# A change to a kernel

A Trainium2 kernel in raw Bass. Each change is traced through the code before it is run; then its result is given, and at the end why.

## The inputs

From the reference program:

~~~python
D_MODEL = 1024
BATCH = 1
SEQ = 256
DEPTH = 2
N_MIXERS = 2
EPS = 1e-6
BLOCK = 128
RET_HEADS = D_MODEL // 256
RET_DK = 256
RET_DV = 2 * RET_DK
RET_QK = RET_HEADS * RET_DK
RET_V = RET_HEADS * RET_DV
RET_IN = 2 * RET_QK + 2 * RET_V
ROPE_BASE = 10000.0
SB_HEADS = D_MODEL // 64
SB_DH = 64
SB_IN = 3 * SB_HEADS * SB_DH
D_FF = 2816
CONV_W = 3
DEPTH_2 = 1
D_MIX = D_MODEL
D_MLSTM = D_MIX // 2
D_MOBA = D_MIX - D_MLSTM
MLSTM_HEADS = 4
MLSTM_HEAD_DIM = D_MLSTM // MLSTM_HEADS
MLSTM_CHUNK = 64
CONV_WIDTH = 4
MOBA_HEADS = 8
MOBA_HEAD_DIM = D_MOBA // MOBA_HEADS
MOBA_BLOCK = 256
MOBA_TOPK = 3
MOBA_Q_CHUNK = 32
N_GROUPS = 4
EXPERTS_PER_GROUP = 8
N_EXPERTS = N_GROUPS * EXPERTS_PER_GROUP
EXPERT_TOPK = 2
D_EXPERT = 512
MOE_ROW_BLOCK = 256
IN_COLS = 4 * D_MLSTM + 2 * MLSTM_HEADS + 3 * D_MOBA
_drawn_inputs = setup_inputs
def setup_inputs(seed=0):
    out = dict(first_inputs(seed))
    for name, value in second_inputs(seed + 1).items():
        if name != "x":
            out[name + "_2"] = value
    return out
def setup_inputs(seed=0):
    import zlib
    import numpy as np
    out = dict(_drawn_inputs(seed))
    spreads = {}
    factors = {'sb_norm': 3.939,
     'b_ada_2': 3.206,
     'g_norm1_2': 8.0,
     'b_conv_2': 128.002,
     'g_mlstm_head_2': 8.0,
     'g_norm2_2': 4.693,
     'b_router_group_2': 64.0,
     'b_router_expert_2': 8.0,
     'g_final_2': 20.82}
    for name, (base, spread) in spreads.items():
        noise = np.random.default_rng([zlib.crc32(name.encode()), seed]).standard_normal(out[name].shape)
        drawn = base * np.exp(spread * noise) if base else spread * noise
        out[name] = __import__('jax').numpy.asarray(drawn.astype(out[name].dtype))
    for name, factor in factors.items():
        out[name] = (out[name] * factor).astype(out[name].dtype)
    return out
~~~

## The kernel

This version passes the check below. Parts that the changes do not touch are left out, as marked.

~~~python
from contextlib import ExitStack
import numpy as np
import concourse.bass as bass
from concourse import mybir
P = 128
D = 1024
T = 256
NT = T // P
KD = D // P
C = 512
EPS = 1e-6
RH, RDK, RDV = 4, 256, 512
RV = RH * RDV
SH, SDH = 16, 64
FF = 2816
FP = FF // P
LH, LDH = 4, 128
MH, MDH = 8, 64
# ... lines 19 to 24 left out
TRI = 3 * P
# ... lines 26 to 28 left out
I32 = mybir.dt.int32
U32 = mybir.dt.uint32
ALU = mybir.AluOpType
ACT = mybir.ActivationFunctionType
# ... lines 33 to 39 stand in the diff
NCONST = _at
NKEPT = CONST["iota"][1]
SMALL = {}
_at = 0
for _name, _n in (("ret_norm", KD), ("sb_norm", KD), ("ffn_norm", 2 * KD), ("g1", KD), ("g2", KD), ("c", KD),
# ... lines 45 to 48 left out
NSMALL = _at
def shape_constants():
    i = np.arange(P)
    s, t = i[:, None], i[None, :]
    out = np.zeros((P, NCONST), np.float32)
    def put(name, value):
        a, b = CONST[name]
# ... lines 56 to 62 stand in the diff
    decay = np.zeros((P, RH, TRI))
    for h in range(RH):
        log_g = np.log(1.0 - 2.0 ** (-5.0 - h))
        diag = np.where(s <= t, np.exp((t - s) * log_g), 0.0)
        decay[:, h] = np.concatenate([diag, np.exp((t - s + P) * log_g), diag], 1) * RDK ** -0.5
# ... lines 68 to 74 left out
def rows(w):
    return w.rearrange("(k p) n -> p k n", p=P)
def weight_plan(A):
    units = []
    def wide(phase, slot, w, c0):
        units.append((phase, slot, [((0, KD), (0, C), rows(w)[:, :, c0:c0 + C])]))
# ... lines 81 to 91 left out
    for u in range(4):
        wide("ret_qk", u % 2, A["ret_w_in"][0], u * C)
    for u in range(8):
        wide("ret_vg", u % 2, A["ret_w_in"][0], (4 + u) * C)
    for u, s in enumerate((2, 0, 1, 2)):
# ... lines 97 to 106 stand in the diff
    ffn_down(1, (2, 0, 1, 2, 0, 1))
    gates = 4 * LH * LDH
    for c0, s in zip((0, C, gates + 8, gates + 8 + C, 2 * C, 3 * C, gates + 8 + 2 * C), (2, 0, 1, 2, 0, 1, 2)):
        wide("mix_in", s, A["w_in_2"][0], c0)
# ... lines 111 to 113 left out
class Link:
    def __init__(self, eng, sem):
        self.eng, self.sem, self.n, self.off = eng, sem, 0, None
    def __call__(self, ins):
        ins.then_inc(self.sem, 1)
        self.n += 1
        self.eng.wait_ge(self.sem, self.n if self.off is None else self.off + self.n)
    def enter(self, i, per):
        self.start, self.per, self.off = self.n, per, i * per
    def leave(self, trips):
        assert self.n - self.start == self.per, (self.n - self.start, self.per)
        self.n, self.off = self.start + trips * self.per, None
def build(nc, A, out):
    units = weight_plan(A)
# ... lines 128 to 130 left out
    halves, count, n_halves = {}, {}, 0
    for phase, ns in phases.items():
        tail = units[ns[-1]][2][0][1]
        halves[phase], count[phase] = n_halves, 2 * len(ns) - (1 if tail == 2 else 0)
        n_halves += count[phase]
    PROJECTIONS = ("ret_out", "down0", "sb_out", "down1", "mix_out")
    holder, before = [None] * 6, []
# ... lines 138 to 140 left out
    with ExitStack() as ctx:
        def sb(name, shape, dt=F32):
            return ctx.enter_context(nc.sbuf_tensor(name, shape, dt))
        names = set()
        def sem(name):
            assert name not in names
            names.add(name)
            return ctx.enter_context(nc.semaphore(name))
        ring = [sb(f"ring{s}", [P, KD * C]) for s in range(3)]
        x = sb("x", [P, NT, D])
        xn = sb("xn", [P, NT, D])
        hT = sb("hT", [P, KD, T])
        const = sb("const", [P, NKEPT])
        small = sb("small", [P, NSMALL])
        stat = sb("stat", [P, 64])
        credit = sb("credit", [P, 8])
# ... lines 157 to 162 left out
        with ExitStack() as moved:
            moved.enter_context(nc.sbuf_tensor("pad0", [P, 1152], F32))
            selT = moved.enter_context(nc.sbuf_tensor("selection_turned", [P, T], F32R))
# ... lines 166 to 171 stand in the diff
            hTl = split.enter_context(nc.sbuf_tensor("h_low", [P, KD, T], F32R))
            w_hi = [split.enter_context(nc.sbuf_tensor(f"w_high{i}", [P, KD, T], F32R)) for i in range(2)]
            w_lo = [split.enter_context(nc.sbuf_tensor(f"w_low{i}", [P, KD, T], F32R)) for i in range(2)]
        ring += [sb(f"ring{s}", [P, KD * C]) for s in range(3, 6)]
        wide = [r[:, :].rearrange("p (k n) -> p k n", k=KD) for r in ring]
        tall = [r[:, :].rearrange("p (k n) -> p k n", k=4) for r in ring]
        def carve(start, *dims):
            n = int(np.prod(dims))
            assert start + n <= ARENA, (start, dims)
            v = arena[:, start:start + n]
            if len(dims) == 2:
                v = v.rearrange("p (a b) -> p a b", a=dims[0])
            if len(dims) == 3:
                v = v.rearrange("p (a b c) -> p a b c", a=dims[0], b=dims[1])
            return v
        ps = ctx.enter_context(nc.psum_tensor("ps", [P, 8, C], F32))
        def k_(name):
            a, b = CONST[name]
            return const[:, a:b] if b <= NKEPT else arena[:, ARENA - NCONST + a:ARENA - NCONST + b]
# ... lines 191 to 197 stand in the diff
        tables_in = sem("tables_in")
        x_in, ident_in, const_in, small_in, row_in = [sem("x_in0"), sem("x_in1")], sem("ident_in"), sem("const_in"), sem("small_in"), sem("row_in")
        out_done, first_in, out_ready = sem("out_done"), sem("first_in"), sem("out_ready")
        x_new = sem("x_new")
        dve_chain, act_chain, over_chain = sem("dve_chain"), sem("act_chain"), sem("over_chain")
        norm_ss, norm_ms, norm_sd, norm_xn = sem("norm_ss"), sem("norm_ms"), sem("norm_sd"), sem("norm_xn")
        norm_tr, norm_ha, norm_hv = sem("norm_tr"), sem("norm_ha"), sem("norm_hv")
        norm_hi, norm_lo = sem("norm_high"), sem("norm_low")
        hi_done, lo_done, wide_mm = sem("hi_done"), sem("lo_done"), sem("wide_mm")
        src_hi, src_lo, tile0_mm = sem("src_high"), sem("src_low"), sem("tile0_mm")
# ... lines 208 to 302 left out
        def tiles_normed(pe, r, k):
            pe.wait_ge(norm_lo, 4 * N_TR[r] + k // 2 + 1)
# ... lines 305 to 330 left out
        def split_high(act, phase, h, i=None, per=0):
            n, m = phases[phase][h // 2], halves[phase] + h
            slot, off = units[n][1], (0 if i is None else i * (per // 4 * 16 * len(units[n][2])))
            if phase == "ret_qk" and h == 0:
                act.wait_ge(first_in, 16)
            else:
                act.wait_ge(ring_in[slot], off + arrivals(n))
            if m >= 2:
                act.wait_ge(wide_mm, (m - 1) if i is None else i * per + (m - 1))
            for raw, (hi,) in pieces(phase, slot, h, (w_hi[m % 2],)):
                nc.scalar.activation(hi, raw, ACT.Copy).then_inc(hi_done, 1)
        def split_low(dve, phase, h, i=None, per=0, eng=nc.vector):
            n, m = phases[phase][h // 2], halves[phase] + h
            slot = units[n][1]
            for c, (raw, (hi, lo)) in enumerate(pieces(phase, slot, h, (w_hi[m % 2], w_lo[m % 2]))):
                dve.wait_ge(hi_done, (2 * m + c + 1) if i is None else i * (2 * per) + (2 * m + c + 1))
                last = eng.tensor_tensor(lo, raw, hi.bitcast(F32), ALU.subtract)
            last.then_inc(lo_done, 1)
        def src_count(phase, h):
            return sum(count[p] for p in PROJECTIONS[:PROJECTIONS.index(phase)]) + h
        def src_high(act, phase, src, h, ready):
            act.wait_ge(*ready(h))
            ks = slice(2 * (h % 4), 2 * (h % 4) + 2)
            nc.scalar.activation(hTh[:, ks, :], src[:, 2 * h:2 * h + 2, :], ACT.Copy).then_inc(src_hi, 1)
        def src_low(dve, phase, src, h):
            dve.wait_ge(src_hi, src_count(phase, h) + 1)
            ks = slice(2 * (h % 4), 2 * (h % 4) + 2)
            nc.vector.tensor_tensor(hTl[:, ks, :], src[:, 2 * h:2 * h + 2, :], hTh[:, ks, :].bitcast(F32),
                                    ALU.subtract).then_inc(src_lo, 1)
        def project_act(act, phase, src, ready, done=0, between=None):
            n = count[phase]
            wide_done(act, halves[phase])
            for h in range(done, min(4, n)):
                src_high(act, phase, src, h, ready)
            for h in range(n):
                if h + 2 < n:
                    wide_done(act, halves[phase] + h + 1)
                    split_high(act, phase, h + 2)
                if h + 4 < n:
                    src_high(act, phase, src, h + 4, ready)
                if between is not None:
                    between(h)
        def project_dve(dve, phase, src, between=None, done=0):
            n = count[phase]
            for h in range(done, min(4, n)):
                src_low(dve, phase, src, h)
            for h in range(n):
                if h + 2 < n:
                    split_low(dve, phase, h + 2)
                if h + 4 < n:
                    src_low(dve, phase, src, h + 4)
                if between is not None:
                    between(h)
        def wide_done(eng, n, i=None, per=0):
            eng.wait_ge(wide_mm, n if i is None else i * per + n)
        def split_ready(pe, phase, h, i=None, per=0):
# ... lines 387 to 394 stand in the diff
                        tiles_normed(nc.tensor, r, k)
                    hi, lo = w_hi[buf][:, k, f * P:(f + 1) * P], w_lo[buf][:, k, f * P:(f + 1) * P]
                    nc.tensor.matmul(o, hi, hTh[:, k, :], start=(k == 0), stop=False)
# ... lines 398 to 409 stand in the diff
                    last = nc.tensor.matmul(o, lo, wh[:, r, :], start=False, stop=(k == KD - 1))
            return last
        def project(pe, phase, between=None):
            n = count[phase]
            for h in range(n):
                if between is not None:
                    between(h)
                buf = split_ready(pe, phase, h)
                pe.wait_ge(src_lo, src_count(phase, h) + 1)
                w = [b[:, :, :].rearrange("p k n -> p (k n)") for b in (w_hi[buf], w_lo[buf])]
                for t in range(NT):
                    for kc in range(2):
                        first, end = (h == 0 and kc == 0), (h == n - 1 and kc == 1)
                        hi, lo = (s[:, 2 * (h % 4) + kc, t * P:(t + 1) * P] for s in (hTh, hTl))
                        for a, b, c in ((hi, 0, 0), (hi, 1, 1), (lo, 0, 2)):
                            for half in range(2):
                                cols = slice(kc * D + half * C, kc * D + (half + 1) * C)
                                last = nc.tensor.matmul(ps[:, 4 + 2 * t + half, :], a, w[b][:, cols],
                                                        start=(first and c == 0), stop=(end and c == 2))
                    if h == n - 1 and t == 0:
                        last.then_inc(tile0_mm, 1)
                last.then_inc(wide_mm, 1)
# ... lines 432 to 460 left out
        r_s, r_d, r_o, r_sq, r_ms, r_sd, r_y, r_t, r_ta, r_tv = (
            sem("r_" + n) for n in ("scores", "decayed", "o", "squares", "means", "roots", "y", "turned",
# ... lines 463 to 466 left out
        ada_acc = carve(8704, 12 * C)
# ... lines 468 to 470 left out
        up_id, up_cv, up_free, up_si, up_h = (
            sem("up_" + n) for n in ("identity", "convolved", "free", "silu", "h"))
        ada_in = [sem("ada_in0"), sem("ada_in1")]
        perm_in = sem("perm_in")
# ... lines 475 to 496 stand in the diff
        om = carve(5128, NT, C)
        va = carve(6152, NT, C)
        hm = carve(7176, NT, C)
        mixT = xn[:, :, :].rearrange("p a (b t) -> p (a b) t", t=T)
# ... lines 501 to 577 left out
        def _(sp):
# ... lines 579 to 614 left out
            def last_downs(r):
                N = TILES * (r + 1) - 2
# ... lines 617 to 621 left out
                for e in range(2):
                    dst, src, done = expert_tile(N + e)
                    sp.dma_start(dst[:, 2:4, :], src[:, 2:4, :]).then_inc(done, 16)
            for N in range(NS):
# ... lines 626 to 632 left out
                dst, src, done = expert_tile(N)
# ... lines 634 to 653 left out
        def _(pool):
# ... lines 655 to 668 left out
            pool.wait_ge(wide_mm, 2)
# ... lines 670 to 672 left out
            with pool.Fori(1, NB) as nb:
                for kh in range(2):
                    pool.wait_ge(ada_used, nb * 2 + (kh - 1))
                    ada_load(nb, kh)
            pool.wait_ge(ada_used, 2 * NB)
            pool.wait_ge(ada_ms, 2)
            for m in range(4):
                pool.dma_start(modr[:, m * KD:(m + 1) * KD],
                               msum[32 * m:32 * m + 1, :].rearrange("a (p k) -> a p k", p=P)).then_inc(mods_in, 16)
# ... lines 682 to 701 stand in the diff
            pool.dma_start(bg[0:LH, 0:1], A["b_gates_2"][0:1, 0:LH].rearrange("a h -> h a")).then_inc(mix_small, 16)
            pool.dma_start(bg[0:LH, 1:2], A["b_gates_2"][0:1, LH:2 * LH].rearrange("a h -> h a")).then_inc(mix_small, 16)
            pool.dma_start(ghead, A["g_mlstm_head_2"][0:1, :].broadcast_to([P, C])).then_inc(mix_small, 16)
            pool.dma_start(sel4[0:LH, :, :].rearrange("p a b -> p (a b)"), A["sel4"]).then_inc(mix_small, 16)
# ... lines 706 to 708 left out
            pool.wait_ge(lo_done, halves["mix_out"])
# ... lines 710 to 712 left out
            pool.dma_start(wr[:, :, 0:NG], A["w_router_group_2"][0].rearrange("(p k) n -> p k n", p=P)).then_inc(r_in, 16)
            pool.dma_start(wr[:, :, NG:], A["w_router_expert_2"][0].rearrange("(p k) n -> p k n", p=P)).then_inc(r_in, 16)
# ... lines 715 to 717 left out
        def _(pe):
            pe.wait_ge(ident_in, 16)
            norm_pe(pe, 0)
            with pe.Fori(0, 2) as i:
                for h in range(4):
                    buf = split_ready(pe, "ret_qk", h, i, 4)
                    pe.wait_ge(rqk_free, i * 4 + (h + 1))
                    by_feature(h, buf, None if h else 0).then_inc(wide_mm, 1)
            with pe.Fori(0, 4) as i:
                for b in range(2):
                    pe.wait_ge(rvg_fa, i * 2 + (b + 1))
                    pe.wait_ge(rvg_fv, i * 2 + (b + 1))
                    for c in range(2):
                        buf = split_ready(pe, "ret_vg", 2 * b + c, i, 4)
# ... lines 732 to 782 left out
            def ffn(l):
                with pe.Fori(0, 5) as i:
                    for h in range(4):
                        buf = split_ready(pe, f"up{l}", h, i, 4)
                        pe.wait_ge(up_free, i * 4 + ((FP + 4) * l + h + 1))
                        by_feature(h, buf, None if h else 2 * l + 1).then_inc(wide_mm, 1)
                        if l == 0:
                            pe.wait_ge(ada_in[h % 2], i * 32 + (16 * (h // 2) + 16))
                            if h % 2 == 0:
                                pe.wait_ge(ada_ev, i * 2 + (h // 2 + 1))
                            ada_part(4 + h // 2, h % 2)
                for h in (20, 21):
                    buf = split_ready(pe, f"up{l}", h)
                    pe.wait_ge(up_free, (FP + 4) * l + h + 1)
                    by_feature(h % 4, buf).then_inc(wide_mm, 1)
                    if l == 0:
                        pe.wait_ge(ada_in[h % 2], 16 * (NB - 1))
                        if h % 2 == 0:
                            pe.wait_ge(ada_ev, NB - 1)
                        ada_part(4, h % 2)
                def last_ada(h):
                    if h == 0:
                        pe.wait_ge(ada_ev, 2 + NB - 1)
                        pe.wait_ge(up_free, 4 + 20)
                        for half in range(2):
                            for m, q in enumerate((0, 1, 3, 4)):
                                last = nc.tensor.matmul(ps[32 * m:32 * (m + 1), 2 + half, :], ones[:, 0:32],
                                                        ada_acc[:, q * D + half * C:q * D + (half + 1) * C],
                                                        start=True, stop=True)
# ... lines 812 to 821 left out
            pe.wait_ge(const_in, 16)
            ffn(0)
            pe.wait_ge(ada_ev, 2 + NB)
            pe.wait_ge(x_new, update(1))
            for g, q in enumerate((2, 5)):
                for half in range(2):
                    last = nc.tensor.matmul(ps[:, 4 + 2 * g + half, :], ones,
                                            ada_acc[:, q * D + half * C:q * D + (half + 1) * C],
# ... lines 830 to 898 stand in the diff
            normed_whole(pe, 5)
            pe.wait_ge(mix_small, 80)
            for g in range(2):
# ... lines 902 to 906 left out
            for h in range(MIX):
                buf = split_ready(pe, "mix_in", h)
# ... lines 909 to 1115 left out
        def _(act):
# ... lines 1117 to 1156 left out
            for h in range(RH):
                ret_squares(h)
                if h >= 1:
                    ret_copy(h - 1)
                if h < 2:
                    split_high(act, "ret_out", h)
            ret_copy(RH - 1)
            project_act(act, "ret_out", yT, yT_ready)
            def ffn(l):
                def pair(b, j, off, split):
                    n = off + (2 * b + j)
                    w0, b0 = SMALL["conv_w"][0], SMALL["conv_b"][0]
                    act.wait_ge(wide_mm, off + (halves[f"up{l}"] + 2 * b + j + 1))
                    if split is not None:
                        split_high(act, f"up{l}", 2 * b + j + 2, split, 8)
                    elif b < 2:
                        split_high(act, f"up{l}", off + 2 * b + j + 2)
                    else:
                        if j == 1:
                            src_high(act, f"down{l}", hff, 0, hff_ready(l))
                        split_high(act, f"down{l}", j)
                        if j == 1:
                            src_high(act, f"down{l}", hff, 1, hff_ready(l))
                    for gv in range(2):
                        at = (l * 2 + gv) * FP
                        last = nc.scalar.activation(
                            cv[:, j, gv * T:(gv + 1) * T], ps[:, (2 * b + j) % 4, gv * T:(gv + 1) * T], ACT.Identity,
                            scale=small[:, bass.ds(n * 3 + (w0 + at * 3 + 2), 1)],
                            bias=small[:, bass.ds(n + (b0 + at), 1)])
                    last.then_inc(up_id, 1)
                    act.wait_ge(up_cv, off + (FP * l + 2 * b + j + 1))
                    nc.scalar.activation(cv[:, j, 0:T], cv[:, j, 0:T], ACT.Silu).then_inc(up_si, 1)
                    if l == 0 and j == 1:
                        act.wait_ge(ada_used, off + (2 * b + 2))
                        nc.scalar.activation(ada_acc[:, bass.ds(off * (C // 2) + b * C, C)], ps[:, 4 + b % 2, :], ACT.Copy)\
                            .then_inc(ada_ev, 1)
                if l == 0:
                    nc.scalar.activation(credit[:, 5:6], small[:, 0:1], ACT.Copy).then_inc(ada_ev, 2)
                with act.Fori(0, 2) as i:
                    nc.scalar.activation(credit[:, 7:8], small[:, 0:1], ACT.Silu)
                    for b in range(4):
                        for j in range(2):
# ... lines 1199 to 1202 left out
                def ada_rest(h):
                    if h == 1:
# ... lines 1205 to 1208 left out
                        nc.scalar.activation(msum[64:128, :].rearrange("p (h n) -> p h n", h=2), ps[64:128, 2:4, :],
                                             ACT.Copy).then_inc(ada_ms, 1)
                    if h == 6:
                        act.wait_ge(ada_used, 2 * NB)
                        nc.scalar.activation(ada_acc[:, (NB - 1) * C:NB * C], ps[:, 0, :], ACT.Copy).then_inc(ada_ev, 1)
                project_act(act, f"down{l}", hff, hff_ready(l), 2, None if l else ada_rest)
            split_high(act, "up0", 0)
            norm_act(act, 1)
# ... lines 1217 to 1264 stand in the diff
            split_high(act, "up1", 1)
            ffn(1)
            split_high(act, "mix_in", 0)
# ... lines 1268 to 1274 left out
            nc.scalar.activation(rows4[0:LH, 2, :], rows4[0:LH, 2, :], ACT.Ln, bias=1.0).then_inc(l_ln, 1)
            w0, b0 = SMALL["conv2_w"][0], SMALL["conv2_b"][0]
            for q in range(4):
# ... lines 1278 to 1281 left out
                for f in range(2):
                    n = 2 * q + f
                    last = nc.scalar.activation(cvm[:, f, :], ps[:, q, f * T:(f + 1) * T], ACT.Identity,
                                                scale=small[:, w0 + 4 * n + 3:w0 + 4 * n + 4],
                                                bias=small[:, b0 + n:b0 + n + 1])
# ... lines 1287 to 1315 left out
            for h in range(MH):
                act.wait_ge(b_mx, h + 1)
                for blk, (c0, c1) in enumerate(((0, P), (P, TRI))):
                    last = nc.scalar.activation(m_sc[h % 3][:, c0:c1], m_sc[h % 3][:, c0:c1], ACT.Exp,
                                                bias=mst[:, 4 * h + blk:4 * h + blk + 1],
# ... lines 1321 to 1393 left out
        def _(dve):
# ... lines 1395 to 1468 left out
            def ffn(l):
                base = (FP + 4) * l
                def pair(b, j, off, split):
# ... lines 1472 to 1500 left out
                    dve.wait_ge(up_free, off + (base + 4 + 2 * b + j + 1))
                    dve.wait_ge(up_si, off + (FP * l + 2 * b + j + 1))
# ... lines 1503 to 1507 left out
                            pair(b, j, i * 8, i)
                link.leave(2)
                for b in range(3):
# ... lines 1511 to 1517 stand in the diff
                mr = modr[:, :].rearrange("p (m k) -> p m k", m=4)
                dve.wait_ge(mods_in, 64)
                ba = b_ada.rearrange("p (m k) -> p m k", m=6)
                dve.wait_ge(perm_in, 16 * (2 + KD))
                for m, row in enumerate((ba[:, 0, :], ba[:, 1, :], perm[:, 0, :], perm[:, 1, :])):
                    last = nc.vector.tensor_tensor(mr[:, m, :], mr[:, m, :], row, ALU.add)
                link(last)
                for n, (sh, scl, g) in enumerate(((0, 1, s_("g1")), (2, 3, perm[:, 2, :]))):
                    nc.vector.tensor_copy(mods[:, 2 * n + 1, :], mr[:, sh, :])
# ... lines 1527 to 1584 stand in the diff
            norm_dve(dve, link, 3)
            nc.vector.memset(credit[:, 0:1], 0.0).then_inc(up_free, 4)
            split_norm(dve, 3, 1)
            split_low(dve, "up1", 1)
# ... lines 1589 to 1600 left out
            row = lambda n: rows4[0:LH, n, :]
# ... lines 1602 to 1928 left out
    A = {n[3:-5]: nc.dram_tensor(n, a.shape, mybir.dt.from_np(a.dtype), kind="ExternalInput").ap()
         for n, a in arrays.items()}
# ... lines 1931 to 1934 left out
~~~

## The check

Each version is built for the chip and then run in the instruction-level simulator with its race detector on. The run must end, and the outputs must be finite and agree with the reference within bounds. A version can fail by a data race, a semaphore race, a deadlock, NaN or inf, wrong values, a read of memory that it has not written, or a refusal by the build. The simulator fills memory that was never written with NaN and refuses most reads of bytes that still belong to an earlier tile.

## Change 1, to the kernel above

~~~diff
--- before.py
+++ after.py
@@ -33,7 +33,7 @@
 AX = mybir.AxisListType.X
 CONST = {}
 _at = 0
-for _name, _n in (("ident", P), ("ones", P), ("after", P), ("before", P), ("upto", P), ("future", TRI),
+for _name, _n in (("ident", P), ("ones", P), ("minus_from", P), ("before", P), ("upto", P), ("future", TRI),
                   ("iota", T), ("decay", RH * TRI), ("cos", 2 * T), ("sin", 2 * T)):
     CONST[_name] = (_at, _at + _n)
     _at += _n
@@ -56,7 +56,7 @@
         out[:, a:b] = value.reshape(P, b - a)
     put("ident", np.eye(P))
     put("ones", np.ones((P, P)))
-    put("after", (s > t))
+    put("minus_from", -1.0 * (s >= t))
     put("before", (s < t))
     put("upto", (s <= t))
     put("future", np.concatenate([np.where(t > s, NEG, 0.0), np.zeros((P, P)), np.where(t > s, NEG, 0.0)], 1))
@@ -97,10 +97,12 @@
         down("ret_out", s, A["ret_w_out"][0], 4 * u, 4)
     ffn_up(0, (0, 1))
     ffn_down(0, (2, 1, 0, 2, 1, 0))
-    for u in range(4):
-        wide("sb_qk", (2, 1)[u % 2], A["sb_w_in"][0], u * C)
     for u in range(2):
         wide("sb_v", (2, 1)[u], A["sb_w_in"][0], (4 + u) * C)
+    w = rows(A["sb_w_in"][0])
+    for u in range(4):
+        units.append(("sb_qk", (2, 1)[u % 2], [((0, KD), (0, T), w[:, :, u * T:(u + 1) * T]),
+                                               ((0, KD), (T, C), w[:, :, D + u * T:D + (u + 1) * T])]))
     for u, s in enumerate((0, 2)):
         down("sb_out", s, A["sb_w_out"][0], 4 * u, 4)
     ffn_up(1, (1, 0))
@@ -166,6 +168,9 @@
             moved.enter_context(nc.sbuf_tensor("pad1", [P, 1024], F32))
             y_hi = moved.enter_context(nc.sbuf_tensor("y_high", [P, D], F32R))
             y_lo = moved.enter_context(nc.sbuf_tensor("y_low", [P, D], F32R))
+            moved.enter_context(nc.sbuf_tensor("pad2", [P, 16000 - 4480], F32))
+            ident_r = moved.enter_context(nc.sbuf_tensor("ident_rounded", [P, P], F32R))
+            hide = moved.enter_context(nc.sbuf_tensor("hide", [P, 2, P], F32R))
         arena = sb("arena", [P, ARENA])
         with ExitStack() as split:
             hTh = split.enter_context(nc.sbuf_tensor("h_high", [P, KD, T], F32R))
@@ -191,7 +196,7 @@
         def s_(name):
             a, b = SMALL[name]
             return small[:, a:b]
-        ident, ones, after, before_m, upto = (k_(n) for n in ("ident", "ones", "after", "before", "upto"))
+        ident, ones, minus_from, before_m, upto = (k_(n) for n in ("ident", "ones", "minus_from", "before", "upto"))
         iota = k_("iota")
         ring_in = [sem(f"ring_in{s}") for s in range(9)]
         half_in = [sem(f"half_in{e}") for e in range(2)]
@@ -387,8 +392,8 @@
             m = halves[phase] + h
             pe.wait_ge(lo_done, (m + 1) if i is None else i * per + (m + 1))
             return m % 2
-        def by_feature(bank, buf, r=None):
-            for f in range(2):
+        def by_feature(bank, buf, r=None, fs=(0, 1)):
+            for f in fs:
                 o = ps[:, bank, f * T:(f + 1) * T]
                 for k in range(KD):
                     if r is not None and f == 0 and k % 2 == 0:
@@ -398,12 +403,14 @@
                     nc.tensor.matmul(o, hi, hTl[:, k, :], start=False, stop=False)
                     last = nc.tensor.matmul(o, lo, hTh[:, k, :], start=False, stop=(k == KD - 1))
             return last
-        def by_token(bank, buf, c):
+        def by_token(bank, buf, c, r=None):
             wh, wl = by_rows(w_hi[buf]), by_rows(w_lo[buf])
             for t in range(NT):
                 o = ps[:, bank + t, :]
                 for r in range(KD // 2):
                     k = c * (KD // 2) + r
+                    if r is not None and t == 0 and k % 2 == 0:
+                        tiles_normed(nc.tensor, r, k)
                     hi, lo = hTh[:, k, t * P:(t + 1) * P], hTl[:, k, t * P:(t + 1) * P]
                     nc.tensor.matmul(o, hi, wh[:, r, :], start=(k == 0), stop=False)
                     nc.tensor.matmul(o, hi, wl[:, r, :], start=False, stop=False)
@@ -475,22 +482,24 @@
         ada_used, ada_ev, ada_zero, ada_mods, ada_ms, mods_in, ada_gsum, ada_gate, ada_c, bias_in = (
             sem("ada_" + n) for n in ("used", "evicted", "zero", "mods", "mods_row", "mods_in", "gate_sum", "gate", "c",
                                       "bias_in"))
-        def sb_extra(buf):
-            flat = buf[:, :, :].rearrange("p a b -> p (a b)")
-            return [flat[:, 2 * TRI * i:2 * TRI * (i + 1)].rearrange("p (a b) -> p a b", a=2) for i in range(2)]
         sqk = carve(0, 8, C)
         sqk_t = sqk.rearrange("p a (b t) -> p (a b) t", b=2)
         sv = carve(4096, NT, D)
-        z_b = [carve(6144 + 768 * i, 2, TRI) for i in range(2)] + sb_extra(xn)
-        l_b = [carve(7680 + 768 * i, 2, TRI) for i in range(2)] + sb_extra(hT)
-        sp_b = [carve(9216 + 768 * i, 2, TRI) for i in range(2)]
-        a_b = [carve(10752 + 768 * i, 2, TRI) for i in range(2)]
+        l_b = [carve(6144 + 768 * i, 2, TRI) for i in range(2)]
+        sp_b = [carve(7680 + 768 * i, 2, TRI) for i in range(2)]
+        a_b = [carve(9216 + 768 * i, 2, TRI) for i in range(2)]
         soT = carve(12288, KD, T)
-        sqk_fa, sqk_fv, sv_a, sv_v = (
-            sem("s_" + n) for n in ("qk_fa", "qk_fv", "v_a", "v_v"))
-        s_z, s_zc, s_l, s_sp, s_m1, s_ex, s_la, s_a, s_m2, s_o, s_ot = (
-            sem("s_" + n) for n in ("z", "zcopy", "log", "softplus", "masked", "excl", "log_a", "a", "a_masked",
-                                    "o", "oT"))
+        minus_ones = carve(16000 + 3 * P, P)
+        GROUPS = SH // 2
+        sqk_fa, sqk_fv, sv_a, sv_v, s_hide = (
+            sem("s_" + n) for n in ("qk_fa", "qk_fv", "v_a", "v_v", "hide"))
+        s_z, s_l, s_sp, s_in, s_a, s_o, s_ot = (
+            sem("s_" + n) for n in ("z", "log", "softplus", "summed", "a", "o", "oT"))
+        def z_bank(g):
+            return 0 if g == GROUPS - 1 else 2 + 2 * (g % 2)
+        def o_region(g):
+            bank, at = (z_bank(g), 0) if g >= GROUPS - 2 else (6 + g // 2 % 2, g % 2 * T)
+            return ps[:, bank, at:at + T]
         qkm = carve(0, 2 * LH, T)
         qka = carve(2048, 2 * MH // 2, T)
         vm = carve(4096, NT, LH * (LDH + 1))
@@ -682,20 +691,6 @@
             for g, m in enumerate((2, 5)):
                 pool.dma_start(gates[:, g, :], A["b_ada_2"][0:1, m * D:(m + 1) * D].broadcast_to([P, D]))\
                     .then_inc(bias_in, 16)
-            def mask(buf, g, ready, done):
-                pool.wait_ge(ready, g + 1)
-                diag = buf[:, :, :].rearrange("p h (b t) -> p h b t", b=3)[:, :, 0:3:2, :]
-                m = before_m.unsqueeze(1).unsqueeze(1).broadcast_to([P, 2, 2, P])
-                nc.gpsimd.tensor_tensor(diag, diag, m, ALU.mult).then_inc(done, 1)
-            pool.wait_ge(const_in, 16)
-            for g in range(0, SH // 2, 2):
-                for d in range(2):
-                    mask(sp_b[d], g + d, s_sp, s_m1)
-                if g >= 2:
-                    for d in range(2):
-                        mask(a_b[d], g - 2 + d, s_a, s_m2)
-            for d in range(2):
-                mask(a_b[d], SH // 2 - 2 + d, s_a, s_m2)
             pool.wait_ge(x_new, update(2))
             pool.dma_start(w8, A["w_in_2"][0].rearrange("(k p) n -> p k n", p=P)[:, :, 4 * LH * LDH:4 * LH * LDH + 8])\
                 .then_inc(mix_small, 16)
@@ -830,69 +825,87 @@
                                             start=True, stop=True)
             last.then_inc(ada_gsum, 1)
             norm_pe(pe, 2)
-            with pe.Fori(0, 2) as i:
-                for h in range(4):
-                    buf = split_ready(pe, "sb_qk", h, i, 4)
-                    pe.wait_ge(sqk_fv if h % 2 else sqk_fa, i * 2 + (h // 2 + 1))
-                    by_feature(h, buf, None if h else 2).then_inc(wide_mm, 1)
-            pe.wait_ge(ada_gate, 4)
             for h in range(4):
                 buf = split_ready(pe, "sb_v", h)
-                by_token(4 + 2 * (h // 2), buf, h % 2).then_inc(wide_mm, 1)
+                by_token(2 * (h // 2), buf, h % 2, 2 if h < 2 else None).then_inc(wide_mm, 1)
             def sb_z(g):
+                pe.wait_ge(sqk_fa, g // 2 + 1)
+                pe.wait_ge(sqk_fv, g // 2 + 1)
                 if g == 0:
-                    pe.wait_ge(sqk_fa, 2 + 4)
-                    pe.wait_ge(sqk_fv, 2 + 4)
+                    pe.wait_ge(sv_a, 2)
+                    pe.wait_ge(sv_v, 2)
+                    pe.wait_ge(s_hide, 1)
+                    pe.wait_ge(ada_gate, 4)
                 if g >= 2:
-                    pe.wait_ge(s_zc, g - 1)
+                    pe.wait_ge(s_a, g - 1)
                 for hh in range(2):
                     rows = slice(hh * SDH, (hh + 1) * SDH)
                     q, k = sqk_t[rows, g, :], sqk_t[rows, KD + g, :]
-                    bank = 2 * (g % 2) + hh
-                    nc.tensor.matmul(ps[:, bank, 0:T], k[:, 0:P], q, start=True, stop=True)
-                    last = nc.tensor.matmul(ps[:, bank, T:TRI], k[:, P:T], q[:, P:T], start=True, stop=True)
+                    z = ps[:, z_bank(g) + hh, :]
+                    nc.tensor.matmul(z[:, 0:T], k[:, 0:P], q, start=True, stop=True)
+                    nc.tensor.matmul(z[:, T:TRI], k[:, P:T], q[:, P:T], start=True, stop=True)
+                for hh in range(2):
+                    diag = ps[:, z_bank(g) + hh, 0:TRI].rearrange("p (b t) -> p b t", b=3)[:, 0:3:2, :]
+                    last = nc.tensor.matmul(diag, ident_r[:, :], hide[:, :, :], start=False, stop=True, skip_group_check=True)
                 last.then_inc(s_z, 1)
-            def sb_excl(g):
-                pe.wait_ge(s_m1, g + 1)
-                if g == 0:
-                    pe.wait_ge(sv_a, 2)
-                    pe.wait_ge(sv_v, 2)
-                else:
-                    pe.wait_ge(s_la, g)
+            def sb_sum(g):
+                pe.wait_ge(s_sp, g + 1)
                 for hh in range(2):
-                    sp = sp_b[g % 2][:, hh, :]
-                    nc.tensor.matmul(ps[:, 4 + hh, 0:T], after, sp[:, 0:T], start=True, stop=False)
-                    nc.tensor.matmul(ps[:, 4 + hh, P:T], ones, sp[:, T:TRI], start=False, stop=True)
-                    last = nc.tensor.matmul(ps[:, 4 + hh, T:TRI], after, sp[:, T:TRI], start=True, stop=True)
-                last.then_inc(s_ex, 1)
+                    z, sp = ps[:, z_bank(g) + hh, :], sp_b[g % 2][:, hh, :]
+                    nc.tensor.matmul(z[:, 0:T], minus_from, sp[:, 0:T], start=False, stop=True, skip_group_check=True)
+                    nc.tensor.matmul(z[:, P:T], minus_ones, sp[:, T:TRI], start=False, stop=True, skip_group_check=True)
+                    last = nc.tensor.matmul(z[:, T:TRI], minus_from, sp[:, T:TRI], start=False, stop=True,
+                                            skip_group_check=True)
+                last.then_inc(s_in, 1)
             def sb_o(g):
-                pe.wait_ge(s_m2, g + 1)
-                if g >= 2:
-                    pe.wait_ge(s_ot, g - 1)
+                pe.wait_ge(s_a, g + 1)
+                if 4 <= g < GROUPS - 2:
+                    pe.wait_ge(s_ot, g - 3)
                 for hh in range(2):
                     h = 2 * g + hh
                     a = a_b[g % 2][:, hh, :]
-                    o = ps[hh * SDH:(hh + 1) * SDH, 6 + g % 2, :]
-                    nc.tensor.matmul(o[:, 0:T], sv[:, 0, h * SDH:(h + 1) * SDH], a[:, 0:T], start=True, stop=False)
+                    o = o_region(g)[hh * SDH:(hh + 1) * SDH, :]
+                    nc.tensor.matmul(o[:, 0:T], sv[:, 0, h * SDH:(h + 1) * SDH], a[:, 0:T], start=True, stop=False,
+                                     skip_group_check=True)
                     last = nc.tensor.matmul(o[:, P:T], sv[:, 1, h * SDH:(h + 1) * SDH], a[:, T:TRI],
-                                            start=False, stop=True)
+                                            start=False, stop=True, skip_group_check=True)
                 last.then_inc(s_o, 1)
-            GROUPS = SH // 2
-            for g in range(4):
+            for u in range(4):
+                buf = split_ready(pe, "sb_qk", 2 * u)
+                if u:
+                    pe.wait_ge(sqk_fa, u)
+                else:
+                    pe.wait_ge(sv_a, 1)
+                    pe.wait_ge(sv_v, 1)
+                by_feature(0, buf, None, (0,))
+                if u >= 1:
+                    sb_z(2 * u - 2)
+                    sb_z(2 * u - 1)
+                by_feature(0, buf, None, (1,)).then_inc(wide_mm, 1)
+                if u >= 2:
+                    sb_o(2 * u - 4)
+                    sb_o(2 * u - 3)
+                buf = split_ready(pe, "sb_qk", 2 * u + 1)
+                if u:
+                    pe.wait_ge(sqk_fv, u)
+                by_feature(1, buf, None, (0,))
+                if u >= 1:
+                    sb_sum(2 * u - 2)
+                by_feature(1, buf, None, (1,)).then_inc(wide_mm, 1)
+                if u >= 1:
+                    sb_sum(2 * u - 1)
+            for g in (6, 7):
                 sb_z(g)
-            for g in range(0, GROUPS, 2):
-                sb_excl(g)
-                if g >= 2:
-                    sb_o(g - 2)
-                    sb_o(g - 1)
-                sb_excl(g + 1)
-                for z in (g + 4, g + 5):
-                    if z < GROUPS:
-                        sb_z(z)
-            sb_o(GROUPS - 2)
-            sb_o(GROUPS - 1)
-            pe.wait_ge(s_ot, SH // 2)
-            project(pe, "sb_out")
+            for g in (4, 5):
+                sb_o(g)
+            pe.wait_ge(s_ot, 6)
+            def last_groups(h):
+                for g in (6, 7):
+                    if h == 1:
+                        sb_sum(g)
+                    if h == 2:
+                        sb_o(g)
+            project(pe, "sb_out", last_groups)
             norm_pe(pe, 3)
             ffn(1)
             norm_pe(pe, 5)
@@ -1217,48 +1230,52 @@
             split_norm(act, 1, 0)
             split_high(act, "up0", 1)
             ffn(0)
-            split_high(act, "sb_qk", 0)
+            split_high(act, "sb_v", 0)
             norm_act(act, 2)
-            nc.scalar.activation(credit[:, 4:5], small[:, 0:1], ACT.Copy).then_inc(sqk_fa, 2)
             split_norm(act, 2, 0)
-            split_high(act, "sb_qk", 1)
-            for h in range(8):
-                wide_done(act, halves["sb_qk"] + h + 1)
-                if h % 2 == 0:
-                    nc.scalar.activation(sqk[:, h, :], ps[:, h % 4, :], ACT.Copy).then_inc(sqk_fa, 1)
-                split_high(act, *(("sb_qk", h + 2) if h < 6 else ("sb_v", h - 6)))
+            split_high(act, "sb_v", 1)
             for h in range(4):
                 wide_done(act, halves["sb_v"] + h + 1)
                 if h % 2:
                     u = h // 2
-                    nc.scalar.activation(sv[:, 0, u * C:(u + 1) * C], ps[:, 4 + 2 * u, :], ACT.Copy).then_inc(sv_a, 1)
-                if h < 2:
-                    split_high(act, "sb_v", h + 2)
+                    nc.scalar.activation(sv[:, 0, u * C:(u + 1) * C], ps[:, 2 * u, :], ACT.Copy).then_inc(sv_a, 1)
+                split_high(act, *(("sb_v", h + 2) if h < 2 else ("sb_qk", h - 2)))
             def sb_log(gs):
                 for g in gs:
-                    z = ps[:, 2 * (g % 2):2 * (g % 2) + 2, 0:TRI]
                     act.wait_ge(s_z, g + 1)
-                    if g >= 4:
-                        act.wait_ge(s_la, g - 3)
-                    link(nc.scalar.activation(l_b[g % 4], z, ACT.Abs, scale=SDH ** -0.5))
-                    nc.scalar.activation(z_b[g % 4], z, ACT.Copy, scale=SDH ** -0.5).then_inc(s_zc, 1)
-                    link(nc.scalar.activation(l_b[g % 4], l_b[g % 4], ACT.Exp, scale=-1.0))
+                    if g >= 2:
+                        act.wait_ge(s_sp, g - 1)
+                    link(nc.scalar.activation(l_b[g % 2], ps[:, z_bank(g):z_bank(g) + 2, 0:TRI], ACT.Abs))
+                    link(nc.scalar.activation(l_b[g % 2], l_b[g % 2], ACT.Exp, scale=-1.0))
                 for g in gs:
-                    nc.scalar.activation(l_b[g % 4], l_b[g % 4], ACT.Ln, bias=1.0).then_inc(s_l, 1)
-            def sb_exp(g):
-                act.wait_ge(s_la, g + 1)
-                nc.scalar.activation(a_b[g % 2], a_b[g % 2], ACT.Exp).then_inc(s_a, 1)
-            act.wait_ge(mods_in, 64)
-            sb_log((0, 1))
-            sb_log((2, 3))
-            for g in range(0, SH // 2, 2):
-                sb_exp(g)
-                sb_exp(g + 1)
-                if g + 4 < SH // 2:
-                    sb_log((g + 4, g + 5))
-                if g >= 4:
-                    split_high(act, "sb_out", g // 2 - 2)
-            project_act(act, "sb_out", soT, soT_ready)
+                    nc.scalar.activation(l_b[g % 2], l_b[g % 2], ACT.Ln, bias=1.0).then_inc(s_l, 1)
+            def sb_exp(gs):
+                for g in gs:
+                    act.wait_ge(s_in, g + 1)
+                    if g >= 2:
+                        act.wait_ge(s_o, g - 1)
+                    nc.scalar.activation(a_b[g % 2], ps[:, z_bank(g):z_bank(g) + 2, 0:TRI], ACT.Exp).then_inc(s_a, 1)
+            for u in range(4):
+                if u >= 2:
+                    sb_exp((2 * u - 4, 2 * u - 3))
+                if u >= 1:
+                    sb_log((2 * u - 2, 2 * u - 1))
+                wide_done(act, halves["sb_qk"] + 2 * u + 1)
+                split_high(act, *(("sb_qk", 2 * u + 2) if u < 3 else ("sb_out", 0)))
+                nc.scalar.activation(sqk[:, u, :], ps[:, 0, :], ACT.Copy, scale=SDH ** -0.5).then_inc(sqk_fa, 1)
+                wide_done(act, halves["sb_qk"] + 2 * u + 2)
+                split_high(act, *(("sb_qk", 2 * u + 3) if u < 3 else ("sb_out", 1)))
+            src_high(act, "sb_out", soT, 0, soT_ready)
+            sb_exp((4, 5))
+            src_high(act, "sb_out", soT, 1, soT_ready)
+            sb_log((6, 7))
+            src_high(act, "sb_out", soT, 2, soT_ready)
+            wide_done(act, halves["sb_out"] + 1)
+            split_high(act, "sb_out", 2)
+            sb_exp((6, 7))
+            wide_done(act, halves["sb_out"] + 2)
+            split_high(act, "sb_out", 3)
+            src_high(act, "sb_out", soT, 3, soT_ready)
             split_high(act, "up1", 0)
             norm_act(act, 3)
             split_norm(act, 3, 0)
@@ -1511,7 +1528,7 @@
                     for j in range(2):
                         pair(b, j, 16, None)
                 project_dve(dve, f"down{l}", hff, None, 2)
-                split_low(dve, ("sb_qk", "mix_in")[l], 0)
+                split_low(dve, ("sb_v", "mix_in")[l], 0)
                 residual(dve, f"down{l}")
             ffn(0)
             def modulations():
@@ -1527,58 +1544,53 @@
                     link(nc.vector.scalar_tensor_tensor(out=mods[:, 2 * n, :], in0=mr[:, scl, :], scalar=1.0,
                                                         in1=g, op0=ALU.add, op1=ALU.mult))
             norm_dve(dve, link, 2)
-            nc.vector.memset(credit[:, 0:1], 0.0).then_inc(sqk_fv, 2)
             split_norm(dve, 2, 1)
-            split_low(dve, "sb_qk", 1)
+            split_low(dve, "sb_v", 1)
             dve.wait_ge(ada_gsum, 1)
             dve.wait_ge(bias_in, 32)
             for half in range(4):
                 gt = gates[:, half // 2, (half % 2) * C:(half % 2 + 1) * C]
                 nc.vector.tensor_tensor(gt, ps[:, 4 + half, :], gt, ALU.add).then_inc(ada_gate, 1)
-            for h in range(8):
-                if h % 2:
-                    wide_done(dve, halves["sb_qk"] + h + 1)
-                    nc.vector.tensor_copy(sqk[:, h, :], ps[:, h % 4, :]).then_inc(sqk_fv, 1)
-                split_low(dve, *(("sb_qk", h + 2) if h < 6 else ("sb_v", h - 6)))
+            nc.vector.tensor_copy(ident_r[:, :], ident)
+            nc.vector.memset(minus_ones, -1.0)
+            for b in range(2):
+                last = nc.vector.tensor_scalar(hide[:, b, :], before_m, -1.0, 2.0 ** 99, ALU.add, ALU.mult)
+            last.then_inc(s_hide, 1)
             for h in range(4):
                 if h % 2:
                     wide_done(dve, halves["sb_v"] + h + 1)
                     u = h // 2
-                    nc.vector.tensor_copy(sv[:, 1, u * C:(u + 1) * C], ps[:, 5 + 2 * u, :]).then_inc(sv_v, 1)
-                if h < 2:
-                    split_low(dve, "sb_v", h + 2)
-            def sb_softplus(g):
-                dve.wait_ge(s_zc, g + 1)
-                dve.wait_ge(s_l, g + 1)
-                if g >= 2:
-                    dve.wait_ge(s_ex, g - 1)
-                nc.vector.scalar_tensor_tensor(out=sp_b[g % 2], in0=z_b[g % 4], scalar=0.0, in1=l_b[g % 4],
-                                               op0=ALU.max, op1=ALU.add).then_inc(s_sp, 1)
-            def sb_log_a(g):
-                link(nc.vector.scalar_tensor_tensor(out=z_b[g % 4], in0=z_b[g % 4], scalar=0.0, in1=l_b[g % 4],
-                                                    op0=ALU.min, op1=ALU.subtract))
-                dve.wait_ge(s_ex, g + 1)
-                if g >= 2:
-                    dve.wait_ge(s_o, g - 1)
-                nc.vector.tensor_tensor(a_b[g % 2], z_b[g % 4], ps[:, 4:6, 0:TRI], ALU.subtract).then_inc(s_la, 1)
-            def sb_copy(g):
-                dve.wait_ge(s_o, g + 1)
-                nc.vector.tensor_copy(soT[:, g, :], ps[:, 6 + g % 2, 0:T]).then_inc(s_ot, 1)
-            for g in range(0, SH // 2, 2):
-                sb_softplus(g)
-                sb_softplus(g + 1)
-                dve.wait_ge(s_sp, g + 2)
-                sb_log_a(g)
-                sb_log_a(g + 1)
-                if g >= 2:
-                    sb_copy(g - 2)
-                    sb_copy(g - 1)
-            split_low(dve, "sb_out", 0)
-            sb_copy(SH // 2 - 2)
-            sb_copy(SH // 2 - 1)
+                    nc.vector.tensor_copy(sv[:, 1, u * C:(u + 1) * C], ps[:, 2 * u + 1, :]).then_inc(sv_v, 1)
+                split_low(dve, *(("sb_v", h + 2) if h < 2 else ("sb_qk", h - 2)))
+            def sb_softplus(gs):
+                for g in gs:
+                    dve.wait_ge(s_l, g + 1)
+                    if g >= 2:
+                        dve.wait_ge(s_in, g - 1)
+                    nc.vector.scalar_tensor_tensor(out=sp_b[g % 2], in0=ps[:, z_bank(g):z_bank(g) + 2, 0:TRI], scalar=0.0,
+                                                   in1=l_b[g % 2], op0=ALU.max, op1=ALU.add).then_inc(s_sp, 1)
+            def sb_copy(gs):
+                for g in gs:
+                    dve.wait_ge(s_o, g + 1)
+                    nc.vector.tensor_copy(soT[:, g, :], o_region(g)).then_inc(s_ot, 1)
+            for u in range(4):
+                if u >= 2:
+                    sb_copy((2 * u - 4, 2 * u - 3))
+                if u >= 1:
+                    sb_softplus((2 * u - 2, 2 * u - 1))
+                split_low(dve, *(("sb_qk", 2 * u + 2) if u < 3 else ("sb_out", 0)))
+                wide_done(dve, halves["sb_qk"] + 2 * u + 2)
+                nc.vector.tensor_copy(sqk[:, 4 + u, :], ps[:, 1, :]).then_inc(sqk_fv, 1)
+                split_low(dve, *(("sb_qk", 2 * u + 3) if u < 3 else ("sb_out", 1)))
             src_low(dve, "sb_out", soT, 0)
-            split_low(dve, "sb_out", 1)
-            project_dve(dve, "sb_out", soT, None, 1)
+            sb_copy((4, 5))
+            src_low(dve, "sb_out", soT, 1)
+            sb_softplus((6, 7))
+            src_low(dve, "sb_out", soT, 2)
+            split_low(dve, "sb_out", 2)
+            split_low(dve, "sb_out", 3)
+            sb_copy((6, 7))
+            src_low(dve, "sb_out", soT, 3)
             modulations()
             split_low(dve, "up1", 0)
             residual(dve, "sb_out")
~~~

### Trace

1. Hunks in order.
 - Constants: `after` becomes `minus_from`, -1 where s>=t.
 - Weight plan: `sb_v` comes first. Each `sb_qk` unit now holds 256 q columns and 256 k columns.
 - Allocation: `pad2`, `ident_r` and `hide` overlay the arena.
 - `by_feature` gains `fs`, and `by_token` gains `r`.
 - SB section: `z_b` goes, `l_b`/`sp_b`/`a_b` shrink to two slots, and `minus_ones`, `z_bank` and `o_region` are new.
 - Pool masks are removed.
 - PE: `sb_z`, `sb_sum` and `sb_o` accumulate in PSUM, interleaved with `sb_qk` and `sb_out`.
 - ACT and DVE are reordered. Semaphores `s_hide` and `s_in` are new; `s_zc`, `s_m1`, `s_ex`, `s_la` and `s_m2` are gone.

2. Weight indices. For u=1 the first half is q columns 256..511, and the second is D+256..D+511. ACT writes `sqk[:, u]` and DVE `sqk[:, 4 + u]`. In `sqk_t`, index g is row g//2, half g%2, and KD+g is row 4+g//2. Group 2 therefore reads q from row 1 and k from row 5, both from unit 1. The layout agrees. The body of `pieces` is left out.

3. Space for the new names. `l_b` is 6144..7680, `sp_b` 7680..9216, `a_b` 9216..10752, `soT` 12288..14336. `minus_ones` starts at 16384. If the moved tensors before `pad2` end at 4480, as its size implies, then `ident_r` is 16000..16128 and `hide` 16128..16384, which is disjoint. `before_m` lies below NKEPT=1280 in `const`. DVE writes ident, `minus_ones` and hide, then increments `s_hide`; the first two carry no increment of their own, but DVE is strict FIFO and the later increment is on a later instruction. `sb_z(0)` waits `s_hide, 1`, and many later increments separate `minus_ones` from its first read in `sb_sum(0)`.

4. Removed waits. Does ACT still need `mods_in, 64` before `sb_log`? It ordered the `msum`-to-`modr` DMAs before the score buffers were written. The addresses of `msum` and `modr` are left out, so this stays open. `ada_acc` at 8704..14848 is last read by the gate sums; `sb_z(0)` waits `ada_gate, 4`, so writes to `sp_b` and `a_b` follow them.

5. Semaphores by hand, u=0. PE fills bank 0 after `sv_a, 1`, `sv_v, 1`, then bank 1. ACT raises `sqk_fa` to 1 and DVE raises `sqk_fv` to 1. At u=1, PE passes both, issues z(0) and z(1), then the third `wide_mm`. ACT takes `sb_log((0, 1))` before waiting for that count; `s_z` 1 and 2 already came earlier on PE. DVE's softplus follows and releases `sb_sum(0)` and `sb_sum(1)`. At u=2, ACT's exps need `s_in` 1 and 2, both issued at u=1, and `sb_z(2)` needs `s_a` 1. No cycle appears.

6. The tail. PE issues z(6) after `s_a` 5 and z(7) after 6, then o(4), o(5), and waits `s_ot, 6`. ACT gives exp(4), exp(5) after `src_high` 0, whose needed `soT` groups were copied at u=2. Project h=0 needs `src_lo`, available. At h=1 `sb_sum(6)` needs `s_sp` 7; DVE reaches it after `src_low` 1. At h=2 `sb_o(6)` needs `s_a` 7, which follows `s_in` from h=1. DVE's `split_low` 3 needs only `wide_mm` of h=1. A deadlock is ruled out on the printed lines. `src_high` writing `hTh` follows `wide_done(sb_qk + 8)`, so the by-feature reads are finished.

7. PSUM banks. z uses 2,3 for even g up to 6, 4,5 for odd g up to 5, and 0,1 for g=7. Reuse by g+2 is gated with `s_a, g - 1`. o(0) and o(1) both sit in bank 6, columns 0:256 and 256:512. DVE's copy of o(0) waits only `s_o` 1, while PE may already write o(1), since `s_a` 2 was required by z(3). The bytes are disjoint, so there is no byte race, but the bank and quadrants coincide and nothing orders the two. The PSUM page of the Trainium skill calls that a collision on hardware. Whether the detector works by bank is not shown by any printed line.

8. Accumulation in `sb_z(0)`, bank 2. The first matmul, `z[:, 0:T]` with `start=True`, sets the bits of columns 0..255. The second, `z[:, T:TRI]` with `start=True`, writes columns 256..383 of the same bank. What does that do to the first one's bits? The PSUM page of the Trainium skill states that a starting matmul clears the bits of the whole 2 KiB bank over the quadrants it writes, leaving data. Both outputs cover 128 partitions, so columns 0..255 are now clear with scores still in place.

9. The next matmul writes `diag`, columns 0..127 and 256..383, with `start=False`. Columns 256..383 have bits set and add: correct. Columns 0..127 have bits clear and are overwritten by hide alone: 0 where s<t, -2^99 elsewhere. The scores of the first diagonal block are lost. Does `skip_group_check=True` alter this? It is named for a check, and nothing printed gives it an effect on the bits.

10. `sb_sum(0)`. `z[:, 0:T]` with `start=False`: columns 0..127 now have bits and add; columns 128..255 are still clear, so the score of the off-diagonal block is replaced by `-minus_from` sums. `ones` then adds onto that. `sb_exp` thus takes exp of the sum without the score for t in 128..255 against s in 0..127. The same holds for every g from 0 to 7, since all run the same two starting matmuls. The old `sb_excl` had finished accumulating in 0:T before its second start, so it was not exposed.

11. Finite or not? In block 0, abs gives 0 or 2^99, exp(-2^99) is 0, ln(1) is 0, and softplus is max(-2^99, 0)+0 = 0. Summed logs are non-positive, so exp stays at most 1. No NaN or inf arises; the values are plain wrong. F32R of 2^99 and 1 are powers of two, so the hide product itself is sound.

12. `sb_o` check. Its `start=True` on columns 0:T is followed by `start=False` on P:T in the same rows, and the other hh uses other quadrants. o(1)'s start clears o(0)'s bits, but o(0) is complete. This part holds. `by_feature` with `fs` split likewise: f=0 is finished before f=1 starts, and interleaved z work lies in other banks.

13. Weighing. The bit clearing in steps 8 to 10 happens on every schedule and damages two of three score blocks in all sixteen heads. The shared bank 6 of step 7 would come first only if the detector judges by bank; the `mods_in` removal rests on unseen lines. The forecast is wrong, finite outputs, with some chance that the simulator clears bits more narrowly and the version passes.

Verdict before the run: it gives wrong values (chance of passing: 24 in 100).

### Result

The version deadlocked.

~~~text
DeadlockException: Deadlock detected!
simulate(): machine quiescent with 41 timeline(s) still parked — deadlock:
  core 0 I-1062: parked on SemWait { wait: SyncWait { sync_type: semaphore, id: 133, ant_name: Some("norm_low"), wait_mode: sem_ge_imm, wait_value: Some(10), wait_reg: None }, receive_overhead_ns: 29 }
  core 0 I-1079: parked on Device
~~~

## Trying a fix

Two of the 41 parked timelines are printed. I-1062 waits for `norm_low` to reach 10; I-1079 is parked on Device. The only printed wait on that semaphore is `tiles_normed`, for `4 * N_TR[r] + k // 2 + 1`. If `N_TR[2]` is 2, as is likely, 10 means `r` 2 and `k` 2. The change gave `by_token` a parameter `r`, but `for r in range(KD // 2)` rebinds it, so `r is not None` holds in every call. With `c` 0, the loop reaches `r` 2, `k` 2. The `ret_vg` loop, whose call is left out, likely calls `by_token` first, when one norm has given only 4 counts; the third norm lies behind this work. A repair must keep the norm index apart from the row index. Renaming the parameter does so for all callers. `by_feature` has no such loop.

~~~diff
--- before.py
+++ after.py
@@ -404,5 +404,5 @@
                     last = nc.tensor.matmul(o, lo, hTh[:, k, :], start=False, stop=(k == KD - 1))
             return last
-        def by_token(bank, buf, c, r=None):
+        def by_token(bank, buf, c, norm=None):
             wh, wl = by_rows(w_hi[buf]), by_rows(w_lo[buf])
             for t in range(NT):
@@ -410,6 +410,6 @@
                 for r in range(KD // 2):
                     k = c * (KD // 2) + r
-                    if r is not None and t == 0 and k % 2 == 0:
-                        tiles_normed(nc.tensor, r, k)
+                    if norm is not None and t == 0 and k % 2 == 0:
+                        tiles_normed(nc.tensor, norm, k)
                     hi, lo = hTh[:, k, t * P:(t + 1) * P], hTl[:, k, t * P:(t + 1) * P]
                     nc.tensor.matmul(o, hi, wh[:, r, :], start=(k == 0), stop=False)
~~~

Calls without a norm index wait for nothing again, and the first two `sb_v` halves wait for 9, 10, 11 and 12, likely what the third norm supplies. No count or space total moves. The run then reaches the new score code for the first time. The second `start=True` in `sb_z`, steps 8 to 10, may give wrong values, and the dropped `mods_in` wait of step 4 may race. Those two hidden risks outweigh the certainty about the rename. Chance of passing: 42 in 100.

The patched version failed with a data race.

~~~text
PsumBankConflict: PSUM bank conflict (core 0): DVE READ(ps) and the earlier PE WRITE(ps) both use PSUM bank 6, partitions 0-31, and nothing orders them: the earlier instruction is PE instruction #2874 and engine DVE is only synchronized with PE instructions through #2872. Two engines may not access one 2048-byte PSUM bank within the same 32-partition quadrant at the same time, reads included and whether or not their bytes overlap (here partitions 0-63 on PE and 0-127 on DVE): the bank is one single-ported RAM per partition and the hardware does not arbitrate. On trn2 the NEFF runs to completion and NRT reports TRAINIUM_NC_ERROR_TYPE_PSUM_COLLISION (NRT_EXEC_COMPLETED_WITH_ERR, code 1004), a colliding read can return corrupted data and a colliding Activation or DVE write is mostly dropped; measured for every pairing of a PE write, an Activation read or write and a DVE read or write in one block, clean across quadrants and across banks. Order the two with a semaphore wait, or put them on different banks. (neuron-cc's scheduler fences such pairs, in a pass concourse does not run; Tile s
~~~

### A second try, on top of the first

The first deadlock is gone; a fault that it hid now shows. The message, cut at its end, names bank 6: a DVE read and PE write #2874, with DVE synchronized only through #2872. Step 7 found this. `o_region` puts groups 0 and 1 in bank 6, while `sb_copy` waits for one group, so copying group 0 meets `sb_o(1)`. Groups 2 and 3 share bank 7 likewise. `sb_o(4)` waits for `s_ot` 1, the copy of group 0 in bank 6. The edit makes copies wait for their whole pair, and groups 4 and 5 for both earlier copies. Steps 8 to 10 give another fault to mend: the second start in `sb_z` clears the written bits of the first block's columns, so later matmuls overwrite those scores. Dropping that start suffices, since the first start already cleared the bank.

~~~diff
--- before.py
+++ after.py
@@ -844,5 +844,5 @@
                     z = ps[:, z_bank(g) + hh, :]
                     nc.tensor.matmul(z[:, 0:T], k[:, 0:P], q, start=True, stop=True)
-                    nc.tensor.matmul(z[:, T:TRI], k[:, P:T], q[:, P:T], start=True, stop=True)
+                    nc.tensor.matmul(z[:, T:TRI], k[:, P:T], q[:, P:T], start=False, stop=True, skip_group_check=True)
                 for hh in range(2):
                     diag = ps[:, z_bank(g) + hh, 0:TRI].rearrange("p (b t) -> p b t", b=3)[:, 0:3:2, :]
@@ -861,5 +861,5 @@
                 pe.wait_ge(s_a, g + 1)
                 if 4 <= g < GROUPS - 2:
-                    pe.wait_ge(s_ot, g - 3)
+                    pe.wait_ge(s_ot, 2)
                 for hh in range(2):
                     h = 2 * g + hh
@@ -1571,6 +1571,6 @@
                                                    in1=l_b[g % 2], op0=ALU.max, op1=ALU.add).then_inc(s_sp, 1)
             def sb_copy(gs):
+                dve.wait_ge(s_o, gs[-1] + 1)
                 for g in gs:
-                    dve.wait_ge(s_o, g + 1)
                     nc.vector.tensor_copy(soT[:, g, :], o_region(g)).then_inc(s_ot, 1)
             for u in range(4):
~~~

PE issues both outputs of a pair back to back and neither waits for a copy of its own pair, so the later DVE wait closes no cycle. Copies 0 and 1 depend on nothing from groups 4 and 5. Score blocks now add onto set bits, with columns 256 to 383 first overwritten on cleared bits. The risks are a simulator that clears only the written columns, which would leave stale sums there, and the dropped `mods_in` wait. Chance of passing: 72 in 100.

The patched version passed the check.

The pass shows both deadlock and bank conflict cured; nothing ran on a chip. No run tested the `start=False` edit alone, and the `ret_vg` call and `N_TR` stayed guesses at left-out lines. The pair wait in `sb_copy` is needed for groups sharing bank 6 or 7, but groups 6 and 7 lie in banks 2 and 0, so the copy of group 6 gives up its overlap with `sb_o(7)`. No race followed the dropped `mods_in` wait.

## Why change 1 failed

The first deciding rule is Python name binding, in the code: a loop target rebinds a parameter of the same name. Before the change the loop name was harmless, since no parameter and no wait used it. A chip would be harmed too (not run): the debugging page lists unsatisfiable waits as a cause of hangs.

The second rule is in the PSUM page and the conflict message: two engines must be ordered by bank and quadrant, even on disjoint bytes. Before the change `6 + g % 2` put neighbouring groups in different banks, and `sb_o` waited for the copy two groups back.

The trace in hindsight. Step 1 recorded that "`by_token` gains `r`", and no later step opened that hunk. `def by_token(bank, buf, c, r=None)` sits just above the unchanged `for r in range(KD // 2)`; one pass with r=None and k=2 shows a norm wait for a caller that asked for none. Step 6's "A deadlock is ruled out on the printed lines" was false: it had examined only the SB section. Step 13's forecast of wrong, finite outputs carried that error on.

Step 7 found the conflict of the second run but left open whether the detector works by bank; it does. The step missed groups 2 and 3 in bank 7.

Step 1 is wrong that `sp_b` and `a_b` shrink: they had two slots before the change, and only `l_b` goes from four to two.

Step 10 has two slips: the matrix is `minus_ones`, not `ones`, and the sums come from `minus_from` as it stands, so "`-minus_from`" has the sign wrong.

Steps 8 to 10 named a fault in the scores that no run showed by itself: the bank conflict stopped the second run, and the patched version had dropped the second start. The PSUM page supports those steps, and the pass agrees with them.

To carry over. When a helper gains a parameter, check that nothing inside it, a loop target included, rebinds the name, and evaluate each new wait for the callers that leave the parameter out.
